# A change to a kernel

A Trainium2 kernel in raw Bass. Each change is traced through the code before it is run; then its result is given, and at the end why.

## The inputs

From the reference program:

~~~python
D_MODEL = 1024
BATCH = 1
SEQ = 512
DEPTH = 1
DEC_BATCH = 8
DEC_SEQ = 1
PAST_LEN = 1024
PAGE_SIZE = 128
N_HEADS = 8
HEAD_DIM = 64
N_KV_HEADS = 2
ATT_WIDTH = N_HEADS * HEAD_DIM
IDX_HEADS = 8
IDX_DIM = 64
TOPK_MAX = 256
Q_BLOCK = 128
N_BUCKETS = 32
MAX_EXACT = N_BUCKETS // 2
MAX_DISTANCE = 128
HG_HEADS = 4
HG_DK = 128
HG_DV = 128
HG_KEY_WIDTH = HG_HEADS * HG_DK
HG_VAL_WIDTH = HG_HEADS * HG_DV
HG_CHUNK = 64
PEER_HEADS = 8
PEER_NKEYS = 128
PEER_EXPERTS = PEER_NKEYS * PEER_NKEYS
PEER_DQ = 256
PEER_TOPK = 16
PEER_BLOCK = 256
PLE_DIM = 256
EPS = 1e-6
IN_SPLITS = (ATT_WIDTH, N_KV_HEADS * HEAD_DIM, N_KV_HEADS * HEAD_DIM,
             IDX_HEADS * IDX_DIM, IDX_DIM, IDX_HEADS,
             HG_KEY_WIDTH, HG_KEY_WIDTH, HG_VAL_WIDTH, HG_VAL_WIDTH,
             D_MODEL, D_MODEL)
IN_WIDTH = sum(IN_SPLITS)
kernel_name = 'dsa_hgrn2_peer_hybrid_step'
rows_gather = jax.vmap(lambda a, i: a[i])
~~~

The reference program's inputs, by name, type and shape:

~~~text
x_prompt: float32 [1, 512, 1024]
x_sample: float32 [8, 1, 1024]
cache_k: float32 [1, 80, 128, 2, 64]
cache_v: float32 [1, 80, 128, 2, 64]
cache_kidx: float32 [1, 80, 128, 64]
state_hgrn: float32 [1, 8, 4, 128, 128]
page_table: int32 [8, 8]
p_prompt: float32 [1, 1, 512, 256]
p_sample: float32 [1, 8, 1, 256]
g_mix: float32 [1, 1024]
w_in: float32 [1, 1024, 5448]
w_branch_a: float32 [1, 512, 1024]
w_branch_b: float32 [1, 512, 1024]
w_out: float32 [1, 1024, 1024]
g_hgrn: float32 [1, 128]
lb_logits: float32 [2, 512]
rel_bias: float32 [32, 8]
g_ffn: float32 [1, 1024]
peer_wq: float32 [1, 1024, 2048]
peer_subkeys: float32 [1, 2, 128, 128]
peer_u: float32 [1, 16384, 1024]
peer_v: float32 [1, 16384, 1024]
g_ple: float32 [1, 1024]
w_ple_gate: float32 [1, 1024, 1024]
w_ple_proj: float32 [1, 256, 1024]
g_final: float32 [1024]
~~~

## The kernel

This version passes the check below. Parts that the changes do not touch are left out, as marked.

~~~python
from contextlib import ExitStack
import math
import numpy as np
import concourse.bass as bass
from concourse import mybir
F32 = mybir.dt.float32
U32 = mybir.dt.uint32
I32 = mybir.dt.int32
ALU = mybir.AluOpType
ACT = mybir.ActivationFunctionType
X = mybir.AxisListType.X
P = 128
D = 1024
DC = D // P
TP = 512
NT = TP // P
TS = 8
N = TP + TS
HALF = N // 2
HD = 64
NH = 8
NQ = NH * HD // P
HG = 4
CH = 32
NCH = TP // CH
PAST = 1024
PG = 128
NPG = PAST // PG
# ... lines 29 to 42 left out
AQ, AK, IQ, HQ, HGT, HF, ZA, ZB, MT = 0, 4, 5, 9, 13, 17, 21, 29, 37
# ... lines 44 to 48 left out
    def sb(self, name, shape, dt=F32):
        return self.ctx.enter_context(self.nc.sbuf_tensor(name, shape, dt))
    def ps(self, name, shape):
        return self.ctx.enter_context(self.nc.psum_tensor(name, shape, F32))
    def sem(self, name):
        return self.nc.alloc_semaphore(name)
class Chain:
    def __init__(self, eng, sem):
        self.eng, self.sem, self.n = eng, sem, 0
    def __call__(self, ins):
        self.n += 1
        ins.then_inc(self.sem, 1)
        self.eng.wait_ge(self.sem, self.n)
# ... lines 62 to 64 left out
        self.before = [0] * n
# ... lines 66 to 75 left out
class Norm:
    def __init__(self, nc, c, turn, gain, sq, rt, ps):
        self.nc, self.c, self.turn, self.gain = nc, c, turn, c.small[gain]
        self.sq, self.rt, self.ps = sq, rt, ps
    def squares(self, act):
# ... lines 81 to 83 left out
        act.wait_ge(s.mean, self.turn + 1)
        self.nc.scalar.activation(halves(self.rt), self.ps, ACT.Sqrt, scale=1.0 / D,
                                  bias=self.c.eps[:, 0:1]).then_inc(s.root, 1)
    def sums(self, pe):
        s = self.c.norm_sems
        for k in range(DC):
            pe.wait_ge(s.squared, self.turn * DC + k + 1)
# ... lines 91 to 95 left out
    def scale(self, dve):
        s, c = self.c.norm_sems, self.c
        dve.wait_ge(s.root, self.turn + 1)
        self.nc.vector.reciprocal(self.rt, self.rt).then_inc(s.recip, 1)
        dve.wait_ge(s.recip, self.turn + 1)
        for k in range(DC):
            self.nc.vector.scalar_tensor_tensor(out=c.h[:, k, :], in0=c.x[:, k, :], scalar=self.gain[:, k:k + 1],
                                                in1=self.rt, op0=ALU.mult, op1=ALU.mult).then_inc(s.scaled, 1)
        dve.wait_ge(s.scaled, self.scaled(DC - 1)[1])
    def scaled(self, k):
        return self.c.norm_sems.scaled, self.turn * DC + k + 1
def constants(nc, a, I, c):
    s_c, s_c2, s_d = a.sem("const_made"), a.sem("bias_row_set"), a.sem("const_loaded")
    with nc.Block() as block:
# ... lines 110 to 146 left out
        def _(sp):
            sp.dma_start(c.x[:, :, :], I["xT"]).then_inc(c.x_loaded, 16)
            for k in ("g_mix", "g_ffn", "g_ple", "g_final", "g_hgrn", "lbl", "pages"):
                sp.dma_start(c.small[k][:, :, :] if k == "lbl" else c.small[k][:, :], I[k]).then_inc(s_d, 16)
            sp.dma_start(c.rb[0:NB, :], I["rel_bias"]).then_inc(s_d, 16)
            sp.wait_ge(s_d, 128)
# ... lines 153 to 156 left out
def project_first(nc, I, O, c, h, proj, ikT, vtok, hitok, iwtok, rev, skew, work):
    RING = 4
    NTL = HQ
    W = REV // 3
    with ExitStack() as ctx:
# ... lines 162 to 171 left out
        s_ik, s_ikc, s_o = a.sem("ik_product"), a.sem("ik_copied"), a.sem("kv_stored")
# ... lines 173 to 177 left out
        def _(sp):
            sp.dma_start(oh[:, :], I["onehot"]).then_inc(s_oh, 16)
            sp.dma_start(wtok[:, :, :], I["w_tok"]).then_inc(s_wt, 16)
            for r in range(RING):
                sp.dma_start(ring[:, r], I["w_t"][r]).then_inc(c.slots.sems[r], 16)
            sp.dma_start(wik[:, :, :], I["w_ik"]).then_inc(s_wi, 16)
            for n in range(RING, NTL):
                sp.wait_ge(s_pp, n - RING + 1)
                sp.dma_start(ring[:, n % RING], I["w_t"][n]).then_inc(c.slots.sems[n % RING], 16)
            sp.wait_ge(s_bc, 1)
            sp.dma_start(skew[:, :, 0:SK - 1],
                         rev[:, REV - SK + 1:REV].unsqueeze(1).to_broadcast([NH, P, SK - 1])).then_inc(s_o, 16)
            sp.wait_ge(s_ct, 2 * TT)
            sp.dma_start(O["v_p"].rearrange("(t p) n -> p t n", p=P), vtok[:, 0:NT, :]).then_inc(s_o, 16)
            sp.dma_start(O["v_s"], vtok[0:TS, NT, :]).then_inc(s_o, 16)
            sp.wait_ge(s_cp, NTL)
            sp.dma_start(O["kT"], proj[:, AK, :]).then_inc(s_o, 16)
            sp.wait_ge(s_ikc, 2)
            sp.dma_start(O["ikT"], ikT[0:HD, :]).then_inc(s_o, 16)
            sp.wait_ge(s_o, 80)
        @block.tensor
        def _(pe):
# ... lines 200 to 218 left out
            for n in range(NTL):
# ... lines 220 to 222 left out
                for j in range(2):
                    for k in range(DC):
                        last = nc.tensor.matmul(pp[:, n % 2, j, 0:HALF], ring[:, n % RING, k, :],
# ... lines 226 to 230 left out
            for j in range(2):
                for k in range(DC):
                    last = nc.tensor.matmul(pp[0:HD, 1, j, 0:HALF], wik[:, k, :], h[:, k, j * HALF:(j + 1) * HALF],
# ... lines 234 to 236 left out
        def _(dve):
# ... lines 238 to 242 left out
            for t in range(TT):
# ... lines 244 to 246 left out
                nc.vector.tensor_copy(hitok[0:m, t, 0:196], pt[0:m, t % 2, 0, P:324]).then_inc(s_ct, 1)
                nc.vector.tensor_copy(hitok[0:m, t, 196:512], pt[0:m, t % 2, 1, 0:316])
                nc.vector.tensor_scalar(iwtok[0:m, t, :], pt[0:m, t % 2, 1, 316:324], NH ** -0.5, None,
                                        ALU.mult).then_inc(s_ct, 1)
            dve.wait_ge(s_ik, 1)
            nc.vector.tensor_copy(halves(ikT[0:HD, :]), pp[0:HD, 1, :, 0:HALF]).then_inc(s_ikc, 1)
            nc.vector.tensor_copy(halves(ikT[HD:P, :]), pp[0:HD, 1, :, 0:HALF]).then_inc(s_ikc, 1)
# ... lines 254 to 265 left out
class HalfTiles:
    RING = 4
    def __init__(self, nc, a, c, I, h, proj, work, name, first, count):
        self.nc, self.I, self.h, self.proj, self.first, self.count = nc, I, h, proj, first, count
# ... lines 270 to 273 left out
    def load(self, eng, n):
        if n >= self.RING:
            eng.wait_ge(self.made, 2 * (n - self.RING) + 2)
        eng.dma_start(self.ring[:, n % self.RING], self.I["w_t"][self.first + n]).then_inc(
            self.slots.sems[n % self.RING], 16)
    def product(self, pe, i):
        n, j = i // 2, i % 2
        if j == 0:
            pe.wait_ge(*self.slots.landed(n))
        if n >= 1:
            pe.wait_ge(self.copied, i - 1)
        for k in range(DC):
            last = self.nc.tensor.matmul(self.pp[:, j, 0:HALF], self.ring[:, n % self.RING, k, :],
                                         self.h[:, k, j * HALF:(j + 1) * HALF], start=(k == 0), stop=(k == DC - 1))
        last.then_inc(self.made, 1)
    def copy(self, act, i, func):
        act.wait_ge(self.made, i + 1)
        self.nc.scalar.activation(self.proj[:, self.first + i // 2, (i % 2) * HALF:(i % 2 + 1) * HALF],
# ... lines 292 to 297 stand in the diff
        ps = a.ps("ix_ps", [P, 2, 512])
        pS = a.ps("sx_ps", [P, 3, 512])
        pX = a.ps("sx_turn_ps", [P, 1, 512])
# ... lines 301 to 330 stand in the diff
            nc.gpsimd.memset(qi[:, :, :, :], 0.0).then_inc(s_z, 1)
            nc.gpsimd.tensor_tensor(wx[:, :, :], c.sel_b[:, :, :],
                                    iwtok[0:TS, NT, :].unsqueeze(1).to_broadcast([TS, TS, NH]), ALU.mult).then_inc(s_g, 1)
            for b in range(1, TS, 2):
                load_keys(pool, b)
        @block.tensor
        def _(pe):
            def score(n):
                t, hd = steps[n]
                S = (t + 1) * P
                r = HD * (hd % 2)
                if n >= 2:
# ... lines 343 to 376 stand in the diff
        @block.scalar
        def _(act):
            def relu(n):
                t, hd = steps[n]
                S = (t + 1) * P
                act.wait_ge(s_ps, n + 1)
                if n >= 2:
                    act.wait_ge(s_ac, n - 1)
                nc.scalar.activation(rl[:, n % 2, 0:S], ps[:, n % 2, 0:S], ACT.Relu,
# ... lines 386 to 404 stand in the diff
        @block.vector
        def _(dve):
            link = Chain(dve, s_v)
            dve.wait_ge(s_z, 1)
            for hd in range(NH):
                r = HD * (hd % 2)
                d = qi[:, :, :, :].rearrange("p a b h -> p (a b h)")[:, hd:hd + 72 * 7 + 1:72]
                nc.vector.tensor_copy(d, proj[r:r + HD, IQ + hd // 2, TP:N]).then_inc(s_q, 1)
            nc.vector.memset(maskp[:, 0, :], 0.0)
            for n, (t, hd) in enumerate(steps):
                S = (t + 1) * P
                dve.wait_ge(s_rl, n + 1)
                if hd == 0:
                    ins = nc.vector.tensor_scalar(sc[:, 0, 0:S], rl[:, n % 2, 0:S], iwtok[:, t, 0:1], None, ALU.mult)
                else:
                    ins = nc.vector.scalar_tensor_tensor(out=sc[:, hd % 2, 0:S], in0=rl[:, n % 2, 0:S],
                                                         scalar=iwtok[:, t, hd:hd + 1],
                                                         in1=sc[:, (hd - 1) % 2, 0:S], op0=ALU.mult, op1=ALU.add)
                ins.then_inc(s_ac, 1)
# ... lines 424 to 430 stand in the diff
                link(nc.vector.tensor_tensor(f[:, t * P:S], f[:, t * P:S], c.causal[:, :], ALU.add))
                for k in range(TOPP // 8):
                    src = f if k == 0 else wk
                    link(nc.vector.max(m8[:, :], src[:, 0:S]))
                    link(nc.vector.match_replace(wk[:, 0:S], m8[:, :], src[:, 0:S], SENT))
                link(nc.vector.tensor_scalar(maskp[:, t, 0:S], wk[:, 0:S], SENT, OFF, ALU.not_equal, ALU.mult))
# ... lines 437 to 439 left out
def load_pages(eng, c, src, dst, b, sem):
    for g in range(NPG):
        page = eng.value_load(c.small["pages"][0:1, b * NPG + g:b * NPG + g + 1], min_val=0, max_val=c.n_phys - 1)
        eng.dma_start(dst[:, g, :], src[bass.ds(page, 1), :, :].rearrange("a p n -> p (a n)")).then_inc(sem, 16)
def attend_prompt(nc, I, c, h, proj, vtok, maskp, maskS, skew, attT, work):
    with ExitStack() as ctx:
# ... lines 446 to 450 left out
        tiles = HalfTiles(nc, a, c, I, h, proj, work, "gate", ZA, MT - ZA)
# ... lines 452 to 462 left out
        at = a.sb("at_att", [P, 1, 512])
        s_l, s_b, s_m, s_n, s_e, s_x, s_c, s_o, s_r, s_a, s_t, s_f = (a.sem("at_" + x) for x in (
            "product", "biased", "masked", "negmax_made", "exp", "turned", "turn_copied", "pv", "recip_made",
            "normalised", "att_turned", "att_copied"))
        block = ctx.enter_context(nc.Block())
        heads = [(t, m, g) for t in range(NT) for m in range(4) for g in range(2)]
# ... lines 469 to 476 stand in the diff
            def logits(n):
                t, m, g = heads[n]
                S = (t + 1) * P
                if n >= 2:
                    pe.wait_ge(s_b, n - 1)
                nc.tensor.matmul(pl[:, n % 2, 0:S], proj[HD * g:HD * g + HD, AQ + m, t * P:S],
                                 proj[HD * g:HD * g + HD, AK, 0:S], start=True, stop=True).then_inc(s_l, 1)
            def turn(n):
                t, m, g = heads[n]
                pe.wait_ge(s_e, n + 1)
                if n >= 2:
                    pe.wait_ge(s_c, n - 1)
                for k in range(t + 1):
                    last = nc.tensor.transpose(px[:, n % 2, k * P:(k + 1) * P], pr[:, n % 2, k * P:(k + 1) * P],
                                               c.ident[:, :])
                last.then_inc(s_x, 1)
            def pv(n):
                t, m, g = heads[n]
# ... lines 495 to 497 left out
                o = (2 * m + g) * HD
                for k in range(t + 1):
                    last = nc.tensor.matmul(po[:, 0, o:o + HD], pT[:, n % 2, k * P:(k + 1) * P],
                                            vtok[:, k, g * HD:g * HD + HD], start=(k == 0), stop=(k == t))
                last.then_inc(s_o, 1)
# ... lines 503 to 505 left out
                    pe.wait_ge(s_f, t)
                for m in range(4):
                    last = nc.tensor.transpose(pa[:, 0, m * P:(m + 1) * P], at[:, 0, m * P:(m + 1) * P],
                                               c.ident[:, :])
                last.then_inc(s_t, 1)
            logits(0)
# ... lines 512 to 519 stand in the diff
        @block.vector
        def _(dve):
            def score(n):
                t, m, g = heads[n]
                S = (t + 1) * P
                h = m + 4 * g
                u = TP - S
# ... lines 527 to 529 left out
                nc.vector.scalar_tensor_tensor(out=lg[:, n % 2, 0:S], in0=pl[:, n % 2, 0:S], scalar=HD ** -0.5,
                                               in1=toep[:, h, u:TP], op0=ALU.mult, op1=ALU.add).then_inc(s_b, 1)
                dve.wait_ge(s_b, n + 1)
                nc.vector.tensor_tensor_reduce(out=lm[:, n % 2, 0:S], in0=lg[:, n % 2, 0:S],
                                               in1=maskp[:, t, 0:S], scale=1.0, scalar=-3.0e38, op0=ALU.add,
                                               op1=ALU.max, accum_out=mx[:, t, h:h + 1]).then_inc(s_m, 1)
                dve.wait_ge(s_m, n + 1)
                nc.vector.tensor_scalar(nm[:, t, h:h + 1], mx[:, t, h:h + 1], -1.0, None, ALU.mult).then_inc(s_n, 1)
            def turned(n):
                t, m, g = heads[n]
                S = (t + 1) * P
                dve.wait_ge(s_x, n + 1)
                if n >= 2:
                    dve.wait_ge(s_o, n - 1)
                nc.vector.tensor_copy(pT[:, n % 2, 0:S], px[:, n % 2, 0:S]).then_inc(s_c, 1)
            pick = Chain(dve, s_k)
            dve.wait_ge(s_i, 16)
            score(0)
# ... lines 548 to 559 stand in the diff
                    nc.vector.reciprocal(rc[:, t, :], sm[:, t, :]).then_inc(s_r, 1)
                    dve.wait_ge(s_r, t + 1)
                    dve.wait_ge(s_o, n + 1)
                    r = rc[:, t, :].rearrange("p (g m) -> p m g", g=2).unsqueeze(3).to_broadcast([P, 4, 2, HD])
                    nc.vector.tensor_tensor(at[:, 0, :].rearrange("p (m g d) -> p m g d", m=4, g=2),
                                            po[:, 0, :].rearrange("p (m g d) -> p m g d", m=4, g=2),
                                            r, ALU.mult).then_inc(s_a, 1)
                    dve.wait_ge(s_t, t + 1)
                    nc.vector.tensor_copy(attT[:, :, t * P:(t + 1) * P],
# ... lines 569 to 575 stand in the diff
                if n >= 2:
# ... lines 577 to 582 stand in the diff
    with ExitStack() as ctx:
        a = Alloc(nc, ctx)
        kc = a.sb("sa_k", [P, 4, NPG, PG])
        vc = a.sb("sa_v", [P, 2, NPG, P])
        more = spare.rearrange("p h n -> p (h n)")[:, 0:2 * NPG * P].rearrange("p (b g n) -> p b g n", b=2, g=NPG)
        values = [vc[:, 0], vc[:, 1], more[:, 0], more[:, 1]] + [kc[:, k] for k in range(4)]
        qa = a.sb("sa_q", [P, TS, TS, NH])
        mx = a.sb("sa_max", [R, 4])
        pr = a.sb("sa_prob", [R, L])
        pT = a.sb("sa_probT", [P, NPG, R])
# ... lines 593 to 597 left out
        pO = a.ps("sa_out_ps", [P, 1, 512])
        s_kl = [a.sem(f"sa_k_loaded{i}") for i in range(4)]
        s_vl = [a.sem(f"sa_v_loaded{i}") for i in range(TS // 2)]
        s_z, s_q, s_pk, s_v, s_e, s_tn, s_tc, s_ov, s_nm = (a.sem("sa_" + x) for x in (
            "zeroed", "qblocks", "kprod", "dve_chain", "exp", "turned", "turn_copied", "out", "negmax"))
# ... lines 603 to 606 left out
        def load_k(eng, b):
            if b >= 4:
                eng.wait_ge(s_pk, b - 3)
            load_pages(eng, c, I["kT"], kc[:, b % 4], b, s_kl[b % 4])
        def load_v(eng, b):
            if b >= 4:
                eng.wait_ge(s_pk, b + 1)
            load_pages(eng, c, I["vC"], values[b], b, s_vl[b // 2])
# ... lines 615 to 637 left out
        def _(dve):
            link = Chain(dve, s_v)
            dve.wait_ge(s_z, 1)
            for m in range(4):
                for g in range(2):
                    h = m + 4 * g
                    d = qa[:, :, :, :].rearrange("p a b h -> p (a b h)")[HD * g:HD * g + HD, h:h + 72 * 7 + 1:72]
                    nc.vector.tensor_scalar(d, proj[HD * g:HD * g + HD, AQ + m, TP:N], HD ** -0.5, None,
                                            ALU.mult).then_inc(s_q, 1)
# ... lines 647 to 649 left out
            nc.vector.tensor_scalar(mx[:, 1:2], mx[:, 0:1], -1.0, None, ALU.mult).then_inc(s_nm, 1)
            dve.wait_ge(s_e, 1)
            link(nc.vector.reciprocal(mx[:, 3:4], mx[:, 2:3]))
            link(nc.vector.tensor_scalar(pr[:, :], pr[:, :], mx[:, 3:4], None, ALU.mult))
            link(nc.vector.tensor_scalar(pn[:, :], c.selT[:, :], pr[:, PAST:L], None, ALU.mult))
# ... lines 655 to 659 left out
            for m in range(4):
                for g in range(2):
                    h = m + 4 * g
                    src = pO[HD * g:HD * g + HD, 0, 0:R].rearrange("p (b h) -> p b h", h=NH)[:, :, h]
                    nc.vector.tensor_copy(attT[HD * g:HD * g + HD, m, TP:N], src).then_inc(s_tc, 1)
        @block.tensor
        def _(pe):
            pe.wait_ge(s_q, NH)
            for b in range(TS):
                pe.wait_ge(s_kl[b % 4], 16 * NPG * (b // 4 + 1))
                q = qa[:, b, :, :].rearrange("p b h -> p (b h)")
                for s0, s1 in pieces:
                    k = (kc[:, b % 4].rearrange("p g n -> p (g n)")[:, s0:s1] if s0 < PAST
                         else proj[:, AK, TP + b:TP + b + 1])
                    last = nc.tensor.matmul(pSf[0:R, s0:s1], q, k, start=(b == 0), stop=False)
                last.then_inc(s_pk, 1)
            for s0, s1 in pieces:
                nc.tensor.matmul(pSf[0:R, s0:s1], c.sel_h[:, :, :].rearrange("p a b -> p (a b)"), rev[:, s0:s1],
                                 start=False, stop=False)
                last = nc.tensor.matmul(pSf[0:R, s0:s1], c.sel_b[:, :, :].rearrange("p a b -> p (a b)"), mk[:, s0:s1],
# ... lines 680 to 682 left out
            for g in range(NPG):
                last = nc.tensor.transpose(pX[:, 0, g * R:(g + 1) * R], pr[:, g * PG:(g + 1) * PG], c.ident[0:R, 0:R])
# ... lines 685 to 687 left out
            nc.tensor.matmul(pO[:, 0, 0:R], vtok[0:TS, NT, :], pnT[:, :], start=True, stop=False,
                             skip_group_check=True)
            for b in range(TS):
                if b % 2 == 0:
                    pe.wait_ge(s_vl[b // 2], 16 * NPG * 2)
                for g in range(NPG):
                    last = nc.tensor.matmul(pO[:, 0, b * NH:(b + 1) * NH], values[b][:, g, :],
# ... lines 695 to 697 left out
class Decays:
    M = CH // 2 - 1
    def __init__(self, nc, a, c, xn, proj, work):
        self.nc, self.c, self.proj = nc, c, proj
        self.free = work
        self.kk = xn[:, 0:HG, :]
        self.ff = proj[:, HF:HF + HG, :]
# ... lines 705 to 715 left out
    def exponentials(self, act):
        nc, lb, ff, bb, dd, q1, k1, q2, el = (self.nc, self.lb, self.ff, self.bb, self.dd, self.q1, self.k1,
# ... lines 718 to 722 left out
        for h in range(HG):
            nc.scalar.activation(dd[:, h, 0:TP], ff[:, h, 0:TP], ACT.Ln).then_inc(s_a, 1)
# ... lines 725 to 733 left out
    def factors(self, dve):
        nc, c, proj, M = self.nc, self.c, self.proj, self.M
        lb, ff, kk, bb, dd, q1, k1, q2, be = (self.lb, self.ff, self.kk, self.bb, self.dd, self.q1, self.k1,
# ... lines 737 to 745 left out
        link(nc.vector.tensor_tensor(lb[:, 5, :], lb[:, 3, :], lb[:, 4, :], ALU.add))
        link(nc.vector.reciprocal(lb[:, 6, :], lb[:, 5, :]))
        link(nc.vector.tensor_tensor(lb[:, 7, :], lb[:, 3, :], lb[:, 6, :], ALU.mult))
        link(nc.vector.tensor_scalar(lb[:, 0, :], lb[:, 7, :], -1.0, 1.0, ALU.mult, ALU.add))
        for h in range(HG):
            nc.vector.tensor_scalar(ff[:, h, :], proj[:, HF + h, :], lb[:, 0, h:h + 1], lb[:, 7, h:h + 1],
                                    ALU.mult, ALU.add).then_inc(s_f, 1)
        dve.wait_ge(s_f, HG)
        for h in range(HG):
            nc.vector.tensor_scalar(kk[:, h, :], ff[:, h, :], -1.0, 1.0, ALU.mult, ALU.add).then_inc(s_f, 1)
        for h in range(HG):
            dve.wait_ge(s_a, 2 + h)
            nc.vector.tensor_tensor_scan(bb[:, h, :], c.reset[:, :], dd[:, h, 0:TP], 0.0, ALU.mult,
                                         ALU.add).then_inc(s_b, 1)
        for h in range(HG):
            dve.wait_ge(s_b, h + 1)
            b = chunks(bb, h)
            nc.vector.tensor_tensor(chunks(dd, h), b, b[:, :, M:M + 1].to_broadcast([P, NCH, CH]),
                                    ALU.subtract).then_inc(s_d1, 1)
        dve.wait_ge(s_f, 2 * HG)
        for h in range(HG):
# ... lines 767 to 769 left out
            nc.vector.tensor_tensor(b, b, be[:, h, :].unsqueeze(2).to_broadcast([P, NCH, CH]),
                                    ALU.subtract).then_inc(s_d2, 1)
            nc.vector.tensor_tensor(q1[:, h, :], q1[:, h, :], proj[:, HQ + h, 0:TP], ALU.mult).then_inc(s_w, 1)
            nc.vector.tensor_tensor(k1[:, h, :], k1[:, h, :], kk[:, h, 0:TP], ALU.mult).then_inc(s_w, 1)
            nc.vector.tensor_tensor(q2[:, h, :], q2[:, h, :], proj[:, HQ + h, 0:TP], ALU.mult).then_inc(s_w, 1)
        for h in range(HG):
            dve.wait_ge(s_e, 4 * HG + h + 1)
            nc.vector.tensor_tensor(dd[:, h, 0:TP], dd[:, h, 0:TP], kk[:, h, 0:TP], ALU.mult).then_inc(s_w, 1)
# ... lines 778 to 780 left out
def hgrn(nc, I, O, c, dec, proj, hitok, hgoT):
    RS = 2 * (P // CH) + 1
    with ExitStack() as ctx:
        a = Alloc(nc, ctx)
        kk, ff, dd, q1, k1, q2, el = dec.kk, dec.ff, dec.dd, dec.q1, dec.k1, dec.q2, dec.el
        k2T = dec.bb[:, :, :].rearrange("p h (t n) -> p h t n", t=NT)
        AT = a.sb("hg_scores", [P, 2, HG, P])
        st = a.sb("hg_state", [P, RS, HG, P])
        oT = hgoT
        ss = a.sb("hg_sample_state", [P, TS, HG, P])
        kv = a.sb("hg_sample_kv", [P, 2, HG, P])
        pA = a.ps("hg_ps_a", [P, 2, 512])
        pB = a.ps("hg_ps_b", [P, 2, 512])
        pO = a.ps("hg_ps_o", [P, 4, 512])
        s_d, s_o = a.sem("hg_loaded"), a.sem("hg_stored")
        s_x, s_xc, s_s, s_sc, s_u, s_st, s_oo, s_oc = (a.sem("hg_" + x) for x in (
            "turned", "turn_copied", "scores_made", "scores_masked", "kv_made", "state", "out_made", "out_copied"))
        s_vc, s_vb, s_ss, s_so = (a.sem("hg_" + x) for x in ("v_used", "v_spread", "sample_state_made", "sample_out"))
        s_m = a.sem("hg_zero_state")
        with nc.Block() as block:
            @block.tensor
            def _(pe):
# ... lines 803 to 810 left out
                def kv_of(n):
                    t, r = n * CH // P, n * CH % P
                    if n >= 2:
                        pe.wait_ge(s_st, (n - 1) * HG)
                    for h in range(HG):
                        last = nc.tensor.matmul(pB[:, n % 2, h * P:(h + 1) * P], k2T[r:r + CH, h, t, :],
                                                hitok[r:r + CH, t, h * P:(h + 1) * P], start=True, stop=True)
# ... lines 818 to 825 left out
                def out(t):
                    pe.wait_ge(s_sc, t + 1)
                    pe.wait_ge(s_st, (4 * t + 3) * HG)
                    if t >= 2:
                        pe.wait_ge(s_oc, t - 1)
                    for h in range(HG):
                        o = pO[:, t % 2, h * P:(h + 1) * P]
                        nc.tensor.matmul(o, hitok[:, t, h * P:(h + 1) * P], AT[:, t % 2, h, :],
                                         start=True, stop=False, skip_group_check=True)
                        for j in range(P // CH):
                            n = t * (P // CH) + j
                            last = nc.tensor.matmul(o[:, j * CH:(j + 1) * CH], st[:, n % RS, h, :],
# ... lines 838 to 862 stand in the diff
                    nc.vector.tensor_copy(k2T[:, h, :, :], pA[:, h % 2, :].rearrange("p (t n) -> p t n", t=NT)
                                          ).then_inc(s_xc, 1)
                dve.wait_ge(s_m, 1)
                for t in range(NT):
                    dve.wait_ge(s_s, t + 1)
                    if t >= 2:
                        dve.wait_ge(s_oo, t - 1)
                    for h in range(HG):
                        ins = nc.vector.scalar_tensor_tensor(out=AT[:, t % 2, h, :], in0=pA[:, t % 2, h * P:(h + 1) * P],
                                                             scalar=3.0e38, in1=c.tri[:, :], op0=ALU.min, op1=ALU.mult)
                    ins.then_inc(s_sc, 1)
                    for j in range(P // CH):
                        n = t * (P // CH) + j
                        dve.wait_ge(s_u, n + 1)
                        if n >= 1:
                            dve.wait_ge(s_st, n * HG)
                        for h in range(HG):
# ... lines 880 to 915 stand in the diff
        a = Alloc(nc, ctx)
        ring = a.sb("mg_ring", [P, RING, 2, DC, P])
        mix = dec.free[:, 0:DC * N].rearrange("p (m n) -> p m n", m=DC)
        tb = a.sb("mg_b", [P, 2, N])
        pa = a.ps("mg_ps_a", [P, 2, 2, 512])
        pb = a.ps("mg_ps_b", [P, 2, 2, 512])
        s_p, s_q, s_ga, s_gb, s_m, s_o, s_x = (a.sem("mg_" + k) for k in (
# ... lines 923 to 925 left out
        sq, rt, sg = dec.kk, dec.ff, proj[:, AQ:AQ + HG, :]
        block = ctx.enter_context(nc.Block())
        @block.sync
        def _(sp):
            for n in range(DC):
                if n >= RING:
                    sp.wait_ge(s_q, 2 * (n - RING) + 2)
                src = I["w_ab"] if n < DC // 2 else I["w_out"]
                k = 2 * n % DC
                sp.dma_start(ring[:, n % RING], src[k:k + 2].rearrange("t p c n -> p t c n")
                             ).then_inc(c.slots.sems[n % RING], 16)
# ... lines 937 to 947 left out
        def _(pe):
# ... lines 949 to 974 left out
            for m in range(DC):
# ... lines 976 to 986 left out
                last.then_inc(s_o, 1)
        @block.vector
        def _(dve):
            link = Chain(dve, s_n)
            def norm(h):
                dve.wait_ge(s_rt, h + 1)
                link(nc.vector.reciprocal(rt[:, h, :], rt[:, h, :]))
                link(nc.vector.scalar_tensor_tensor(out=hgoT[:, h, :], in0=hgoT[:, h, :],
                                                    scalar=c.small["g_hgrn"][:, 0:1], in1=rt[:, h, :],
                                                    op0=ALU.mult, op1=ALU.mult))
                link(nc.vector.tensor_tensor(hgoT[:, h, :], hgoT[:, h, :], proj[:, HGT + h, :], ALU.mult))
            def gate_att(m):
                dve.wait_ge(s_p, m + 1)
                nc.vector.tensor_tensor(halves(mix[:, m, :]), pa[:, m % 2, :, 0:HALF], halves(proj[:, ZA + m, :]),
                                        ALU.mult).then_inc(s_ga, 1)
# ... lines 1002 to 1006 left out
            for h in range(HG):
                dve.wait_ge(s_sg, h + 1)
                link(nc.vector.tensor_tensor(hgoT[:, h, :], hgoT[:, h, :], sg[:, h, :], ALU.mult))
            gate_att(DC - 2)
            gate_att(DC - 1)
            for m in range(DC):
# ... lines 1013 to 1015 left out
                nc.vector.tensor_tensor(halves(tb[:, m % 2, :]), pb[:, m % 2, :, 0:HALF], halves(proj[:, ZB + m, :]),
                                        ALU.mult).then_inc(s_gb, 1)
                dve.wait_ge(s_gb, m + 1)
                dve.wait_ge(s_ga, m + 1)
                nc.vector.tensor_tensor(mix[:, m, :], mix[:, m, :], tb[:, m % 2, :], ALU.add).then_inc(s_m, 1)
            for m in range(DC):
                dve.wait_ge(s_o, m + 1)
                nc.vector.tensor_tensor(halves(x[:, m, :]), pa[:, m % 2, :, 0:HALF], halves(x[:, m, :]),
                                        ALU.add).then_inc(s_x, 1)
            dve.wait_ge(s_x, DC)
def queries(nc, I, c, xn, S, scratch):
    RING = 4
    NG = 2 * PH
    TT = NT + 1
    with ExitStack() as ctx:
# ... lines 1031 to 1043 left out
        def _(sp):
            sp.dma_start(sk[:, :, :], I["subkeys"]).then_inc(s_k, 16)
            for n in range(NG):
                if n >= RING:
                    sp.wait_ge(s_p, n - RING + 1)
                sp.dma_start(ring[:, n % RING], I["w_q"][n]).then_inc(c.slots.sems[n % RING], 16)
# ... lines 1050 to 1090 left out
def pick_and_expand(nc, I, c, xn, stage, A_dram, W_dram, gs):
    UR, GR = 4, 8
# ... lines 1093 to 1095 left out
    PLAIN, LATE = 11, 1
# ... lines 1097 to 1099 left out
    with ExitStack() as ctx:
# ... lines 1101 to 1106 left out
        S = stage[:, 1, 0:TT * NG * P].rearrange("p (t g k) -> p t g k", t=TT, g=NG)
# ... lines 1108 to 1138 left out
        def _(pool):
            def load(dst, src, tile):
                pool.wait_ge(s_pu, tile)
                pool.dma_start(dst, src).then_inc(gs.s_first, 16)
# ... lines 1143 to 1152 left out
        def _(sp):
            def load(tile, r):
                sp.dma_start(u[:, r], I["uT"][tile]).then_inc(s_u[r], 16)
# ... lines 1156 to 1175 left out
        def _(pe):
# ... lines 1177 to 1210 left out
            first = (PLAIN + LATE) * UR
# ... lines 1212 to 1269 left out
        def _(dve):
# ... lines 1271 to 1308 left out
            for t in range(TT):
# ... lines 1310 to 1313 left out
                nc.vector.tensor_tensor(se[0:m, t, 2], ex[0:m, t], sm[0:m, t, 1].unsqueeze(2).to_broadcast(
                    [m, PH, PK]), ALU.mult).then_inc(s_t, 1)
# ... lines 1316 to 1350 left out
def gather_experts(nc, gs, x):
    E = gs.E
    NG = E1 // E
    with ExitStack() as ctx:
# ... lines 1355 to 1359 left out
        s_h, s_pv, s_ac = (a.sem("ev_" + k) for k in ("hidden", "product", "added"))
        block = ctx.enter_context(nc.Block())
        def pick(src, g):
            return src[bass.ds(g, 1)].rearrange("g p e d -> p (g e) d")
        @block.sync
        def _(sp):
            sp.dma_start(H[1][:, :, :], gs.asrc[1]).then_inc(s_a[1], 16)
            with sp.Fori(1, NG // 2) as i:
                for b in range(2):
                    sp.wait_ge(s_pv, i * (2 * DC) + (b - 1) * DC)
                    sp.dma_start(H[b][:, :, :], pick(gs.asrc, i * 2 + b)).then_inc(s_a[b], 16)
                    sp.dma_start(v[:, b], pick(gs.vsrc, i * 2 + b)).then_inc(s_v[b], 16)
        @block.scalar
        def _(act):
            with act.Fori(1, NG // 2) as i:
                for b in range(2):
                    act.wait_ge(s_h, i * (2 * E) + (b - 1) * E)
                    act.dma_start(w[:, b], pick(gs.wsrc, i * 2 + b)).then_inc(s_w[b], 16)
        @block.vector
        def _(dve):
            def hide(b, loaded):
# ... lines 1381 to 1386 left out
                for e in range(E):
                    nc.vector.tensor_tensor(H[b][:, e, :], H[b][:, e, :], w[:, b, e, :], ALU.mult).then_inc(s_h, 1)
            def add(m, made, before):
# ... lines 1390 to 1392 left out
                nc.vector.tensor_tensor(halves(x[:, m, :]), pv[:, m % 4, :, 0:HALF], halves(x[:, m, :]),
                                        ALU.add).then_inc(s_ac, 1)
# ... lines 1395 to 1429 left out
def per_layer_input(nc, I, c, xn, x):
    RING = 4
    PC = 2
    with ExitStack() as ctx:
# ... lines 1434 to 1444 left out
        def _(sp):
            sp.dma_start(pT[:, :, :], I["pT"]).then_inc(s_i, 16)
            for n in range(DC):
                if n >= RING:
                    sp.wait_ge(s_p, n - RING + 1)
                sp.dma_start(ring[:, n % RING], I["w_gp"][n]).then_inc(c.slots.sems[n % RING], 16)
# ... lines 1451 to 1476 left out
        def _(dve):
            norm.scale(dve)
            for n in range(DC):
# ... lines 1480 to 1482 left out
                nc.vector.tensor_tensor(halves(gd[:, n % 2, :]), pb[:, n % 2, :, 0:HALF], halves(sg[:, n % 2, :]),
                                        ALU.mult).then_inc(s_g, 1)
                dve.wait_ge(s_g, n + 1)
                nc.vector.tensor_tensor(x[:, n, :], x[:, n, :], gd[:, n % 2, :], ALU.add).then_inc(s_x, 1)
            dve.wait_ge(s_x, DC)
def final_norm(nc, c, dst):
    with ExitStack() as ctx:
# ... lines 1490 to 1492 left out
        s_o = a.sem("y_stored")
# ... lines 1494 to 1504 left out
        def _(sp):
            for k in range(0, DC, 2):
                sp.wait_ge(*norm.scaled(k + 1))
                sp.dma_start(dst[:, k:k + 2, :], c.h[:, k:k + 2, :]).then_inc(s_o, 16)
            sp.wait_ge(s_o, 16 * DC // 2)
class Tiles:
    pass
def build(nc, I, O, scratch):
    with ExitStack() as ctx:
# ... lines 1514 to 1529 left out
        with ExitStack() as mid:
# ... lines 1531 to 1533 left out
            c.pick = b.sb("pick", [TS, TS, P])
            constants(nc, a, I, c)
            c.n_phys = I["kidxT"].shape[0]
            proj = b.sb("proj", [P, MT, N])
            vtok = b.sb("vtok", [P, NT + 1, P])
            hitok = b.sb("hitok", [P, NT + 1, 512])
# ... lines 1540 to 1560 left out
        with ExitStack() as mid:
            stage = Alloc(nc, mid).sb("stage", [P, 2, P * P])
            S = stage[:, 1, 0:(NT + 1) * 2 * PH * P].rearrange("p (t g k) -> p t g k", t=NT + 1, g=2 * PH)
# ... lines 1564 to 1580 left out
def kernel(**inputs):
# ... lines 1582 to 1584 left out
    def tiles(w):
# ... lines 1586 to 1622 left out
    I, sent = {}, {}
    for name, arr in arrays.items():
        arr = np.ascontiguousarray(arr)
        sent["in_" + name] = arr
        I[name] = nc.dram_tensor("in_" + name, arr.shape, mybir.dt.from_np(arr.dtype), kind="ExternalInput").ap()
    shapes = {"yT": [P, DC, N], "kT": [P, N], "v_p": [TP, P], "v_s": [TS, P], "ikT": [HD, N],
              "hg_p": [P, HG, P], "hg_s": [P, TS, HG, P]}
    O = {k: nc.dram_tensor("out_" + k, s, F32, kind="ExternalOutput").ap() for k, s in shapes.items()}
    scratch = {"rev": nc.dram_tensor("scratch_rev", [NH, P, SK], F32).ap(),
               "A": nc.dram_tensor("scratch_a", [E1, P, N], F32).ap(),
               "W": nc.dram_tensor("scratch_w", [E1, P, N], F32).ap()}
# ... lines 1634 to 1644 left out
~~~

## The check

Each version is built for the chip and then run in the instruction-level simulator with its race detector on. The run must end, and the outputs must be finite and agree with the reference within bounds. A version can fail by a data race, a semaphore race, a deadlock, NaN or inf, wrong values, a read of memory that it has not written, or a refusal by the build. The simulator fills memory that was never written with NaN and refuses most reads of bytes that still belong to an earlier tile.

## Change 1, to the kernel above

~~~diff
--- before.py
+++ after.py
@@ -292,6 +292,7 @@
                                   self.pp[:, i % 2, 0:HALF], func).then_inc(self.copied, 1)
 def index_keys(nc, I, c, h, proj, ikT, iwtok, maskp, maskS, work):
     R = TS * NH
+    KR = 4
     with ExitStack() as ctx:
         a = Alloc(nc, ctx)
         tiles = HalfTiles(nc, a, c, I, h, proj, work, "hgw", HQ, ZA - HQ)
@@ -301,30 +302,35 @@
         rl, sc = rest_of(work)
         wk = a.sb("ix_work", [P, TP])
         m8 = a.sb("ix_max8", [P, 8])
-        kx = a.sb("sx_kidx", [HD, 2, NPG, PG])
+        kx = a.sb("sx_kidx", [HD, KR, NPG, PG])
         qi = a.sb("sx_iq", [HD, TS, TS, NH])
         wx = a.sb("sx_iw", [TS, TS, NH])
         wb = a.sb("sx_iwT", [R, TS])
         srl = a.sb("sx_relu", [R, L])
         s_ps, s_rl, s_ac, s_v = (a.sem("ix_" + x) for x in ("product", "relu", "accumulated", "chain"))
-        s_xl = [a.sem(f"sx_kidx_loaded{i}") for i in range(2)]
+        s_xl = [a.sem(f"sx_kidx_loaded{i}") for i in range(KR)]
         s_z, s_g, s_q, s_px, s_wT, s_sc, s_srl, s_cp = (a.sem("sx_" + x) for x in (
             "zeroed", "iwmask", "qblocks", "product", "iwturned", "scores", "relued", "iwT_copied"))
         block = ctx.enter_context(nc.Block())
         pSf = pS[:, :, :].rearrange("p a b -> p (a b)")
         pieces = ((0, 512), (512, 1024), (1024, L))
         steps = [(t, hd) for t in range(1, NT) for hd in range(NH)]
+        first = 2 * NH
+        more = tiles.RING + TS // 4
         def load_keys(eng, b):
-            if b >= 2:
-                eng.wait_ge(s_px, b - 1)
-            load_pages(eng, c, I["kidxT"], kx[:, b % 2], b, s_xl[b % 2])
+            if b >= KR:
+                eng.wait_ge(s_px, b - KR + 1)
+            load_pages(eng, c, I["kidxT"], kx[:, b % KR], b, s_xl[b % KR])
         @block.sync
         def _(sp):
             for n in range(tiles.RING):
                 tiles.load(sp, n)
             for b in range(0, TS, 2):
                 load_keys(sp, b)
-            for n in range(tiles.RING, tiles.count):
+                if b == 2:
+                    for n in range(tiles.RING, more):
+                        tiles.load(sp, n)
+            for n in range(more, tiles.count):
                 tiles.load(sp, n)
         @block.gpsimd
         def _(pool):
@@ -343,34 +349,35 @@
                     pe.wait_ge(s_rl, n - 1)
                 nc.tensor.matmul(ps[:, n % 2, 0:S], proj[r:r + HD, IQ + hd // 2, t * P:(t + 1) * P],
                                  ikT[r:r + HD, 0:S], start=True, stop=True).then_inc(s_ps, 1)
-            for n in range(NH):
+            for n in range(first):
                 score(n)
+                if n % 2:
+                    tiles.product(pe, n // 2)
             pe.wait_ge(s_g, 1)
             nc.tensor.transpose(pX[0:R, 0, 0:TS], wx[:, :, :].rearrange("p a b -> p (a b)"),
                                 c.ident[0:TS, 0:TS]).then_inc(s_wT, 1)
             pe.wait_ge(s_q, NH)
             for b in range(TS):
-                pe.wait_ge(s_xl[b % 2], 16 * NPG * (b // 2 + 1))
+                pe.wait_ge(s_xl[b % KR], 16 * NPG * (b // KR + 1))
                 q = qi[:, b, :, :].rearrange("p b h -> p (b h)")
                 for s0, s1 in pieces:
-                    k = (kx[:, b % 2].rearrange("p g n -> p (g n)")[:, s0:s1] if s0 < PAST
+                    k = (kx[:, b % KR].rearrange("p g n -> p (g n)")[:, s0:s1] if s0 < PAST
                          else ikT[0:HD, TP + b:TP + b + 1])
                     last = nc.tensor.matmul(pSf[0:R, s0:s1], q, k, start=(b == 0), stop=(b == TS - 1))
                 last.then_inc(s_px, 1)
                 if b % 2:
-                    tiles.product(pe, b // 2)
+                    tiles.product(pe, first // 2 + b // 2)
             pe.wait_ge(s_srl, 1)
             pe.wait_ge(s_cp, 1)
             for s0, s1 in pieces:
                 last = nc.tensor.matmul(pSf[0:TS, s0:s1], wb[:, :], srl[:, s0:s1], start=True, stop=True)
             last.then_inc(s_sc, 1)
-            i = TS // 2
-            for n in range(NH, len(steps)):
+            i = first // 2 + TS // 2
+            for n in range(first, len(steps)):
                 score(n)
-                if n % NH == NH - 1:
-                    for _ in range(4):
-                        tiles.product(pe, i)
-                        i += 1
+                for _ in range({1: 3, 5: 1}.get(n % NH, 0)):
+                    tiles.product(pe, i)
+                    i += 1
             while i < 2 * tiles.count:
                 tiles.product(pe, i)
                 i += 1
@@ -386,19 +393,20 @@
                                      scale=HD ** -0.5).then_inc(s_rl, 1)
             def copy(i):
                 tiles.copy(act, i, ACT.Identity if i < 2 * (HF - HQ) else ACT.Sigmoid)
-            for n in range(NH):
+            for n in range(first):
                 relu(n)
-            for i in range(TS // 2):
+                if n % 2:
+                    copy(n // 2)
+            for i in range(first // 2, first // 2 + TS // 2):
                 copy(i)
             act.wait_ge(s_px, TS)
             nc.scalar.activation(srl[:, :], pSf[0:R, 0:L], ACT.Relu, scale=HD ** -0.5).then_inc(s_srl, 1)
-            i = TS // 2
-            for n in range(NH, len(steps)):
+            i = first // 2 + TS // 2
+            for n in range(first, len(steps)):
                 relu(n)
-                if n % NH == NH - 1:
-                    for _ in range(4):
-                        copy(i)
-                        i += 1
+                for _ in range({1: 3, 5: 1}.get(n % NH, 0)):
+                    copy(i)
+                    i += 1
             while i < 2 * tiles.count:
                 copy(i)
                 i += 1
@@ -424,7 +432,7 @@
                 dve.wait_ge(s_ac, n + 1)
                 if hd < NH - 1:
                     continue
-                if t == 1:
+                if t == 2:
                     dve.wait_ge(s_wT, 1)
                     nc.vector.tensor_copy(wb[:, :], pX[0:R, 0, 0:TS]).then_inc(s_cp, 1)
                 f = sc[:, 1, :]
@@ -469,8 +477,9 @@
         @block.sync
         def _(sp):
             src = bass.AP(tensor=skew.tensor, offset=P - 1, ap=[[SK - 1, P], [P * SK, NH], [1, TP]])
+            tiles.load(sp, 0)
             sp.dma_start(toep[:, :, :], src).then_inc(s_i, 16)
-            for n in range(tiles.count):
+            for n in range(1, tiles.count):
                 tiles.load(sp, n)
         @block.tensor
         def _(pe):
@@ -512,8 +521,8 @@
             for n in range(len(heads)):
                 if n + 1 < len(heads):
                     logits(n + 1)
+                turn(n)
                 tiles.product(pe, n)
-                turn(n)
                 pv(n)
                 if n % 8 == 7:
                     att(n // 8)
@@ -548,12 +557,12 @@
             for n in range(len(heads)):
                 if n + 1 < len(heads):
                     score(n + 1)
+                turned(n)
                 if n < TOPS // 8 - 1:
                     pick(nc.vector.max(m8[:, :], maskS[:, :]))
                     pick(nc.vector.match_replace(maskS[:, :], m8[:, :], maskS[:, :], SENT))
                 elif n == TOPS // 8 - 1:
                     pick(nc.vector.tensor_scalar(maskS[:, :], maskS[:, :], SENT, OFF, ALU.not_equal, ALU.mult))
-                turned(n)
                 if n % 8 == 7:
                     t = n // 8
                     dve.wait_ge(s_e, n + 1)
@@ -569,7 +578,8 @@
                                           pa[:, 0, :].rearrange("p (m n) -> p m n", m=4)).then_inc(s_f, 1)
         @block.scalar
         def _(act):
-            for n, (t, m, g) in enumerate(heads):
+            def exp(n):
+                t, m, g = heads[n]
                 S = (t + 1) * P
                 h = m + 4 * g
                 act.wait_ge(s_n, n + 1)
@@ -577,6 +587,10 @@
                     act.wait_ge(s_x, n - 1)
                 nc.scalar.activation(pr[:, n % 2, 0:S], lm[:, n % 2, 0:S], ACT.Exp, bias=nm[:, t, h:h + 1],
                                      accum_out=sm[:, t, h:h + 1]).then_inc(s_e, 1)
+            exp(0)
+            for n in range(len(heads)):
+                if n + 1 < len(heads):
+                    exp(n + 1)
                 tiles.copy(act, n, ACT.Sigmoid)
 def sample_attention(nc, I, c, proj, vtok, rev, mk, attT, spare, dec):
     R = TS * NH
@@ -838,25 +852,44 @@
                                                     q2[:, h, n * CH:(n + 1) * CH], start=False,
                                                     stop=(j == P // CH - 1), skip_group_check=True)
                     last.then_inc(s_oo, 1)
+                def spread(b):
+                    if b >= 1:
+                        pe.wait_ge(s_vc, b)
+                    nc.tensor.matmul(pO[:, 2, :], c.pick[:, b, :], hitok[0:TS, NT, :],
+                                     start=True, stop=True).then_inc(s_vb, 1)
+                def sample_out(b):
+                    pe.wait_ge(s_ss, b + 1)
+                    for h in range(HG):
+                        last = nc.tensor.matmul(pO[:, 3, h * TS + b:h * TS + b + 1], ss[:, b, h, :],
+                                                proj[:, HQ + h, TP + b:TP + b + 1], start=True, stop=True)
+                    last.then_inc(s_so, 1)
                 for t in range(NT):
+                    spread(2 * t)
                     scores(t)
                     for j in range(P // CH):
                         kv_of(t * (P // CH) + j)
+                    if t >= 1:
+                        sample_out(2 * t - 1)
                     out(t)
-                for b in range(TS):
-                    if b >= 2:
-                        pe.wait_ge(s_vc, b - 1)
-                    nc.tensor.matmul(pO[:, 2 + b % 2, :], c.pick[:, b, :], hitok[0:TS, NT, :],
-                                     start=True, stop=True).then_inc(s_vb, 1)
-                pe.wait_ge(s_ss, TS)
-                pe.wait_ge(s_st, NCH * HG)
-                for b in range(TS):
-                    for h in range(HG):
-                        last = nc.tensor.matmul(pB[:, 0, h * TS + b:h * TS + b + 1], ss[:, b, h, :],
-                                                proj[:, HQ + h, TP + b:TP + b + 1], start=True, stop=True)
-                last.then_inc(s_so, 1)
+                    spread(2 * t + 1)
+                    sample_out(2 * t)
+                sample_out(TS - 1)
             @block.vector
             def _(dve):
+                def sample(b):
+                    if b == 0:
+                        dve.wait_ge(s_d, 16)
+                    dve.wait_ge(s_vb, b + 1)
+                    for h in range(HG):
+                        ins = nc.vector.tensor_scalar(kv[:, b % 2, h, :], pO[:, 2, h * P:(h + 1) * P],
+                                                      kk[:, h, TP + b:TP + b + 1], None, ALU.mult)
+                    ins.then_inc(s_vc, 1)
+                    dve.wait_ge(s_vc, b + 1)
+                    for h in range(HG):
+                        ins = nc.vector.scalar_tensor_tensor(out=ss[:, b, h, :], in0=ss[:, b, h, :],
+                                                             scalar=ff[:, h, TP + b:TP + b + 1], in1=kv[:, b % 2, h, :],
+                                                             op0=ALU.mult, op1=ALU.add)
+                    ins.then_inc(s_ss, 1)
                 nc.vector.memset(st[:, 0, :, :], 0.0).then_inc(s_m, 1)
                 for h in range(HG):
                     dve.wait_ge(s_x, h + 1)
@@ -880,36 +913,27 @@
                             nc.vector.scalar_tensor_tensor(out=st[:, (n + 1) % RS, h, :], in0=st[:, n % RS, h, :],
                                                            scalar=el[:, h, n:n + 1], in1=pB[:, n % 2, h * P:(h + 1) * P],
                                                            op0=ALU.mult, op1=ALU.add).then_inc(s_st, 1)
+                    sample(2 * t)
                     dve.wait_ge(s_oo, t + 1)
                     nc.vector.tensor_copy(oT[:, :, t * P:(t + 1) * P], pO[:, t % 2, :].rearrange("p (h n) -> p h n", h=HG)
                                           ).then_inc(s_oc, 1)
-                dve.wait_ge(s_d, 16)
-                for b in range(TS):
-                    dve.wait_ge(s_vb, b + 1)
-                    if b >= 2:
-                        dve.wait_ge(s_ss, b - 1)
-                    for h in range(HG):
-                        ins = nc.vector.tensor_scalar(kv[:, b % 2, h, :], pO[:, 2 + b % 2, h * P:(h + 1) * P],
-                                                      kk[:, h, TP + b:TP + b + 1], None, ALU.mult)
-                    ins.then_inc(s_vc, 1)
-                    dve.wait_ge(s_vc, b + 1)
-                    for h in range(HG):
-                        ins = nc.vector.scalar_tensor_tensor(out=ss[:, b, h, :], in0=ss[:, b, h, :],
-                                                             scalar=ff[:, h, TP + b:TP + b + 1], in1=kv[:, b % 2, h, :],
-                                                             op0=ALU.mult, op1=ALU.add)
-                    ins.then_inc(s_ss, 1)
-                dve.wait_ge(s_so, 1)
-                nc.vector.tensor_copy(oT[:, :, TP:N], pB[:, 0, 0:HG * TS].rearrange("p (h b) -> p h b", h=HG)
+                    sample(2 * t + 1)
+                dve.wait_ge(s_so, TS)
+                nc.vector.tensor_copy(oT[:, :, TP:N], pO[:, 3, 0:HG * TS].rearrange("p (h b) -> p h b", h=HG)
                                       ).then_inc(s_oc, 1)
                 dve.wait_ge(s_oc, NT + 1)
             @block.sync
             def _(sp):
                 sp.dma_start(ss[:, :, :, :], I["state"]).then_inc(s_d, 16)
+                for b in range(0, TS - 2, 2):
+                    sp.wait_ge(s_ss, b + 2)
+                    sp.dma_start(O["hg_s"][:, b:b + 2], ss[:, b:b + 2]).then_inc(s_o, 16)
                 sp.wait_ge(s_st, NCH * HG)
                 sp.dma_start(O["hg_p"], st[:, NCH % RS, :, :]).then_inc(s_o, 16)
-                sp.wait_ge(s_ss, TS)
-                sp.dma_start(O["hg_s"], ss[:, :, :, :]).then_inc(s_o, 16)
-                sp.wait_ge(s_o, 32)
+                for b in range(TS - 2, TS):
+                    sp.wait_ge(s_ss, b + 1)
+                    sp.dma_start(O["hg_s"][:, b], ss[:, b]).then_inc(s_o, 16)
+                sp.wait_ge(s_o, 16 * (TS // 2 + 2))
 def merge(nc, I, c, proj, attT, hgoT, dec, x):
     RING = 4
     with ExitStack() as ctx:
~~~

### Trace

1. Hunks in order.
   - `index_keys`: `KR = 4`, `kx` goes from 2 to 4 slots, and `s_xl` from 2 to 4 semaphores. `first = 16`; `more = 4 + 2 = 6`.
   - SP there: ring loads 4 and 5 move between the key loads of b=2 and b=4.
   - PE there: 16 scores with 8 products interleaved, then 8 key steps with 4 products, then the remaining scores with 3+1 products per t. ACT copies follow. On DVE the `wb` copy moves from t==1 to t==2.
   - `attend_prompt`: `tiles.load(sp, 0)` precedes the `toep` load; on PE, `turn` precedes `product`; on DVE, `turned` precedes `pick`; on ACT, `exp(n+1)` precedes `copy(n)`.
   - `hgrn`: sample work is interleaved with the prompt work. `spread` uses `pO[:, 2]`, `sample_out` uses `pO[:, 3]`, and `s_so` counts per sample. The `hg_s` store is split into five.

2. Key slots. `load_keys(b)` for b>=4 waits `s_px >= b-3`, so b=4 waits 1 and b=7 waits 4. Slot b%4 was last read by step b-4, whose increment is number b-3: exact. PE waits `16*8*(b//4+1)`: 128, then 256. Each slot semaphore is fed by one queue (even b on SP, odd on Pool), and its second batch starts only after PE has passed the first wait. No count can mix.

3. Does SP block in a cycle? `tiles.load(4)` waits `made >= 2`, load 5 waits `made >= 4`. These sit before key loads 4 and 6. PE makes products 0..7 during the first 16 scores, before any key wait; these need tiles 0..3, all loaded first. So `made` reaches 8 without any key. Key 4 then waits `s_px >= 1`, from b=0, whose load precedes. The key phase runs products 8..11, hence tiles 4 and 5, the two hoisted. The later loads 6.. follow key 6, which waits `s_px >= 3`; b=2 is loaded. Product 9 at b=3 needs tile 4, already issued. No cycle.

4. Products against copies. `product(i)` with n>=1 waits `copied >= i-1`; bank j was last used by i-2, copied at count i-1. For i=2, `copied >= 1`. ACT order: relu 0, relu 1, copy 0, relu 2, relu 3, copy 1. PE order: score 0, score 1, product 0, score 2, score 3, product 1. Score n waits `s_rl >= n-1`; relu n waits `s_ac >= n-1`. Score 4 waits `s_rl >= 3`, that is relu 2, which follows copy 0, which needs product 0, already issued. Fine.

5. DVE across t==1 and t==2. Steps 0..7 are t=1, 8..15 are t=2. DVE after step 7 does the top-k for t=1 with no external wait now. At step 15 it waits `s_wT >= 1`. PE issues the transpose after score 15 and product 7, gated by `s_g` from Pool. Score 15 needs `s_rl >= 14`, relu 13 needs `s_ac >= 12`; relu 15 needs `s_ac >= 14`. DVE reaches step 15 with all of these met, and product 7 needs `copied >= 6`, from copy 5 after relu 11. `s_g` needs Pool's memset and multiply only, before its key loads. `s_q` is met by DVE's opening copies. Closed. With the old place, DVE at step 7 would have waited for a transpose behind score 15; the move matches `first`.

6. `wb` is read by PE after `s_srl` and `s_cp`. ACT's `srl` waits `s_px >= 8`, after copies 8..11. PE finishes b=7 with product 11 waiting `copied >= 10`: copy 9 waits `made >= 10`, earlier. Fine. Then score 16 waits `s_rl >= 15`, already met; relu 16 waits `s_ac >= 15`. The next scores write `ps`, not `pS`. The `pSf[0:TS]` overwrite of the scores follows `s_srl`.

7. Product totals. Steps 16..23 (t=3): after n%8==1, three products, and after n%8==5, one; i runs 12..15, then `while` to 2*count = 2*12 = 24. PE and ACT use the same formula. `HalfTiles` count is `ZA - HQ` = 12, and copies keep index order. Does the `sc` half t==3 use other resources? DVE after step 23 is unchanged.

8. Space: `kx` grows by 2*8*128*4 = 8192 bytes per partition. The rest of the live set (`proj` 37*520*4 = 76,960 bytes, `work`, `x`, `h`) lies partly in omitted lines, so the total cannot be formed. Later scopes hold large tiles too (`stage` is 131,072 bytes, with `proj` gone); `sample_attention` holds `kc` and `vc`, 24,576 bytes, plus others, beside `proj`. In `index_keys` the own buffers are `kx` 16,384, `qi` 2,048, `wk` 2,048, `srl` about 4,100, and `wx`, `wb`, `m8` small: about 25 KB. `sample_attention` has `kc` 16,384, `vc` 8,192, `qa` 2,048, `pr` about 4,100, `pT` 2,048: more than that, though which outer tiles live with it is unprinted. `hgrn` also has `AT` 4,096, `st` 18,432, `ss` 16,384, `kv` 4,096: 43 KB.

9. `attend_prompt`. PE: `turn(n)` waits `s_e >= n+1`; then `product(n)` waits `copied >= n-1`. ACT: exp 0, exp 1, copy 0, exp 2, copy 1. `exp(n+1)` waits `s_n >= n+2` and `s_x >= n`, from turn n-1. Before copy n, ACT needs score n+1, which DVE does before `turned(n)`. Score n+1 needs logits n+1, issued before turn n. Trip n=2: PE product 2 waits `copied >= 1` (copy 0, after exp 1). Copy 1 follows exp 2, needing `s_x >= 1`, turn 0. Exp 3 needs turn 1, already passed. Product n needs copy n-2, after exp n-1, needing `s_x >= n-2`. No cycle. The `lm` reuse: DVE's score lines 527 to 529 are left out; score n+2 writes `lm[n%2]`, read by exp n. Score n+2 runs after `turned(n)`, whose `s_x >= n+1` follows `s_e >= n+1`. Ordered.

10. At n%8==7, DVE waits `s_e >= n+1`, `s_o >= n+1`; PE `pv(n)` waits, in lines left out, presumably concern `s_c`, which `turned(n)` already raised. `att` waits for `s_a`, raised by DVE. `logits(n+1)` precedes it and needs `s_b >= n`. `sm` for t is complete at exp n. `load(sp,0)` before `toep` has no wait for n<4. The load ring slot sequence is unchanged.

11. `hgrn`, PE: spread 2t, scores, four `kv_of`, `sample_out(2t-1)`, out, spread 2t+1, `sample_out(2t)`. DVE per t: scores mask, four state updates, sample 2t, out copy after `s_oo`, sample 2t+1. Run t=0: spread 0; kv and states; `out(0)` waits `s_sc >= 1`, `s_st >= 12`; spread 1 waits `s_vc >= 1` from sample 0, which needs `s_vb >= 1` and `s_d`. `sample_out(0)` waits `s_ss >= 1`. t=1: spread 2 waits `s_vc >= 2`, sample 1, which follows the out copy needing `s_oo >= 1`, already issued. `sample_out(1)` waits `s_ss >= 2`. Final `sample_out(7)` waits `s_ss >= 8`. No cycle.

12. Is `pO[:, 2]` safe with one bank? `spread(b)` waits `s_vc >= b`, on the last of four in-order reads, so DVE's reads are done. `kv[b%2]` is rewritten two samples later without the removed `s_ss >= b-1` wait. Sample b writes `kv` after sample b-2's second loop read it on the same DVE. Between them sample b-1 waited only `s_vc`, raised by a DVE instruction behind those in-order reads, which already covers them; also, sample b waits `s_vb >= b+1`, and PE's spread b precedes... For b=2: spread 2 is issued after `sample_out(0)`, which waited `s_ss >= 1`, so `s_vb` carries that. For b=3: spread 3 follows `sample_out(1)`, `s_ss >= 2`. For b=5: `sample_out(3)` at t=2 precedes spread 5. For b=4: spread 4 follows `sample_out(2)`. The chain holds for every b.

13. `pO[:, 3]`: PE writes disjoint columns `h*TS+b`, each start and stop, nothing accumulating, and DVE reads only after `s_so >= 8`. `first_mm` clears only bits, by the Trainium skill's PSUM page, so earlier columns stay. DVE reads of `pO[:, 0..2]` are other banks. `proj`, `kk`, `ff` sample columns were ready before.

14. Stores: SP waits `s_ss` 2, 4, 6 and stores pairs; `ss` of those is not written again, and PE only reads. Then `s_st >= 64`, then `s_ss` 7 and 8. `s_ss` rises on the last of four in-order DVE operations. Stores number 3+1+2 = 6, so 96; the wait is `16*(4+2)` = 96. `O["hg_s"][:, b]` and `ss[:, b]` are both [P, HG, P]. `st` slot 16%9 = 7 is final after 64. Step 1's count of stores was five for `hg_s`, consistent.

15. No fault was followed to a failure. The riskiest access is the `kv` reuse with its wait removed; the `sample_out(b-2)` wait on `s_ss`, passed on through `s_vb`, closes it. The remaining risk is SBUF space for 8 KiB of `kx`, whose total cannot be formed. A pass is the likelier result.

Verdict before the run: it passes the check (chance of passing: 84 in 100).

### Result

The version passed the check.

## Why change 1 passed

A near version deadlocked:

~~~text
DeadlockException: Deadlock detected!
simulate(): machine quiescent with 11 timeline(s) still parked — deadlock:
  Core 0: SP waits for PE, PE waits for SP.
  The program has branches, so an instruction said to be still to come may never run.
  Core 0: SP is stuck at I-797 (TensorLoad, kernel.py:445): sx_product (Sem145) is 2 and must be >= 3. PE I-1622 (Matmult, kernel.py:361) would add 1, but comes 11 instructions after I-1610, where PE is stuck; 5 more instructions would add to it.
[cut]
~~~

From that version to this one (the hunks that bear on the fault; 4 others are left out):

~~~diff
--- before.py
+++ after.py
@@ -316,8 +317,9 @@
         steps = [(t, hd) for t in range(1, NT) for hd in range(NH)]
         first = 2 * NH
+        more = tiles.RING + TS // 4
         def load_keys(eng, b):
-            if b >= 2:
-                eng.wait_ge(s_px, b - 1)
-            load_pages(eng, c, I["kidxT"], kx[:, b % 2], b, s_xl[b % 2])
+            if b >= KR:
+                eng.wait_ge(s_px, b - KR + 1)
+            load_pages(eng, c, I["kidxT"], kx[:, b % KR], b, s_xl[b % KR])
         @block.sync
         def _(sp):
@@ -326,5 +328,8 @@
             for b in range(0, TS, 2):
                 load_keys(sp, b)
-            for n in range(tiles.RING, tiles.count):
+                if b == 2:
+                    for n in range(tiles.RING, more):
+                        tiles.load(sp, n)
+            for n in range(more, tiles.count):
                 tiles.load(sp, n)
         @block.gpsimd
~~~

The place that could most easily break is the load queue on SP. With `first = 2 * NH`, products 0 to 7 use tiles 0 to 3. PE calls `tiles.product(pe, first // 2 + b // 2)` at b=1, so product 8 needs tile 4. That product stands before key step b=2 on PE.

In the near version SP's code put every key load before tile 4. Its `load_keys` for b=4 waited for `b - 1` = 3, and the third `s_px` increment comes from b=2, behind product 8. The message agrees: `sx_product` "is 2 and must be >= 3", SP and PE waiting on each other. The wait at I-1610 is cut; likely it is product 8's `self.slots.landed(n)` for tile 4.

Here `if b == 2:` with `range(tiles.RING, more)`, more=6, issues tiles 4 and 5 before key 4. Their waits, `made` at 2 and 4, are met during the first 16 scores. Products 8 to 11 use only those tiles. The wait `b - KR + 1` is 1 for key 4 and 3 for key 6. With the new wait but no hoist, key 6 would still hold tile 4 back (not run). The rule comes from the code and the message: a queue parked on a wait issues nothing behind it.

On a chip. No chip run of this version is shown, and a pass in the simulator leaves that open.

The trace in hindsight. Step 3 decided it: it ran the hoisted loads 4 and 5 against the key waits and found no cycle; such a cycle is the fault the near version shows. Step 12 has one false phrase: "sample b-1 waited only `s_vc`". `sample` also runs `dve.wait_ge(s_vb, b + 1)`, so sample b-1 waited `s_vb >= b` too; the step's conclusion stands. Step 10 rests on left-out waits in `pv` ("presumably concern `s_c`"), step 9 leaves the unprinted lines in `score` open, and step 8 could not form the space total. The pass settles, for the build and the simulator, that space fits and that no race or deadlock was reported there. Step 15 ranked the `kv` reuse as riskiest, while the near failure was in the load order.

To carry over. When products that need later ring tiles are moved among steps fed by the same load queue, check that each tile's load is issued ahead of any load whose wait is met only after the product that needs the tile.
